# A change to a kernel

A Trainium2 kernel in Tile. Each change is traced through the code before it is run; then its result is given, and at the end why.

## The inputs

From the reference program:

~~~python
D_MODEL = 1024
BATCH = 1
SEQ = 256
DEPTH = 2
MIX_WIDTH = D_MODEL
MLA_HEADS = 8
MLA_V = (MIX_WIDTH // 2) // MLA_HEADS
MLA_NOPE = 64
MLA_ROPE = 32
MLA_Q_LORA = D_MODEL // 4
MLA_KV_LORA = D_MODEL // 8
FOX_HEADS = 8
FOX_HEAD_DIM = (MIX_WIDTH // 2) // FOX_HEADS
FOX_W = FOX_HEADS * FOX_HEAD_DIM
IN_SPLITS = (MLA_Q_LORA, MLA_KV_LORA, MLA_ROPE, FOX_W, FOX_W, FOX_W, FOX_HEADS)
IN_COLS = sum(IN_SPLITS)
Q_BLOCK = 128
ROPE_THETA = 10000.0
D_FF = D_MODEL * 7 // 2
N_EXPERTS = 8
TOP_K = 2
EPS = 1e-6
kernel_name = "hybrid_mla_fox_adaln_moe_trunk"
_drawn_inputs = setup_inputs
def setup_inputs(seed: int = 0) -> dict:
    key = jax.random.key(seed)
    ks = jax.random.split(key, 24)
    L, LD, LM = DEPTH, (DEPTH + 1) // 2, DEPTH // 2
    D, F, E = D_MODEL, D_FF, N_EXPERTS
    def nrm(k, shape, scale):
        return jax.random.normal(k, shape, jnp.float32) * scale
    def gain(k, shape):
        return 1.0 + 0.05 * jax.random.normal(k, shape, jnp.float32)
    positions = (jnp.arange(SEQ, dtype=jnp.int32)[None, :]
                 + jax.random.randint(ks[2], (BATCH, 1), 0, 1024, dtype=jnp.int32))
    return {
        "x": nrm(ks[0], (BATCH, SEQ, D), 1.0),
        "c": nrm(ks[1], (BATCH, D), 1.0),
        "positions": positions,
        "ada_w": nrm(ks[3], (L, D, 6 * D), 0.5 * D ** -0.5),
        "ada_b": nrm(ks[4], (L, 6 * D), 0.02),
        "attn_norm_g": gain(ks[5], (L, D)),
        "w_in": nrm(ks[6], (L, D, IN_COLS), D ** -0.5),
        "q_norm_g": gain(ks[7], (L, MLA_Q_LORA)),
        "w_uq": nrm(ks[8], (L, MLA_Q_LORA, MLA_HEADS * (MLA_NOPE + MLA_ROPE)), MLA_Q_LORA ** -0.5),
        "kv_norm_g": gain(ks[9], (L, MLA_KV_LORA)),
        "w_ukv": nrm(ks[10], (L, MLA_KV_LORA, MLA_HEADS * (MLA_NOPE + MLA_V)), MLA_KV_LORA ** -0.5),
        "fox_forget_b": jax.random.uniform(ks[11], (L, FOX_HEADS), jnp.float32, 1.0, 4.0),
        "mla_out_g": gain(ks[12], (L, MLA_HEADS * MLA_V)),
        "fox_out_g": gain(ks[13], (L, FOX_W)),
        "w_o": nrm(ks[14], (L, MIX_WIDTH, D), MIX_WIDTH ** -0.5),
        "ffn_norm_g": gain(ks[15], (L, D)),
        "dense_w_gate": nrm(ks[16], (LD, D, F), D ** -0.5),
        "dense_w_up": nrm(ks[17], (LD, D, F), D ** -0.5),
        "dense_w_down": nrm(ks[18], (LD, F, D), F ** -0.5),
        "router_w": nrm(ks[19], (LM, D, E), D ** -0.5),
        "moe_w_gate": nrm(ks[20], (LM, E, D, F), D ** -0.5),
        "moe_w_up": nrm(ks[21], (LM, E, D, F), D ** -0.5),
        "moe_w_down": nrm(ks[22], (LM, E, F, D), F ** -0.5),
        "final_norm_g": gain(ks[23], (D,)),
    }
def setup_inputs(seed=0):
    import zlib
    import numpy as np
    out = dict(_drawn_inputs(seed))
    spreads = {}
    factors = {'q_norm_g': 5.492, 'mla_out_g': 2.803, 'fox_out_g': 3.305}
    for name, (base, spread) in spreads.items():
        noise = np.random.default_rng([zlib.crc32(name.encode()), seed]).standard_normal(out[name].shape)
        drawn = base * np.exp(spread * noise) if base else spread * noise
        out[name] = __import__('jax').numpy.asarray(drawn.astype(out[name].dtype))
    for name, factor in factors.items():
        out[name] = (out[name] * factor).astype(out[name].dtype)
    return out
~~~

## The kernel

This version passes the check below. Parts that the changes do not touch are left out, as marked.

~~~python
import math
from collections import deque
from contextlib import ExitStack
from functools import partial
from itertools import islice
import numpy as np
import concourse.bass as bass
import concourse.tile as tile
from concourse import mybir
from concourse.bass import ds
from concourse._compat import with_exitstack
F32 = mybir.dt.float32
# ... lines 13 to 15 left out
U32 = mybir.dt.uint32
AF = mybir.ActivationFunctionType
ALU = mybir.AluOpType
AX = mybir.AxisListType
P = 128
D = 1024
KD = D // P
S = 256
NB = S // P
H = 8
HD = 64
ROPE = 32
FF = 3584
NF = FF // P
E = 8
CH = 7
FC = FF // CH
NFC = FC // P
# ... lines 34 to 38 left out
CAP = P
# ... lines 40 to 42 left out
C_ID, C_FREQ, C_PHASE, C_SIGN, C_TRI, C_ONES, C_IOTA, C_MASK = 0, 128, 129, 130, 132, 260, 388, 516
# ... lines 44 to 64 left out
    def __init__(self, nc_tile, at=0):
        self.tile, self.at, self.last = nc_tile, at, -1
class Stream:
    def __init__(self, nc, sources, pieces, raw_pool, split_pool, fold):
        self.nc, self.sources, self.pieces = nc, sources, pieces
        self.raw_pool, self.fold = raw_pool, fold
# ... lines 71 to 73 left out
        self.raw, self.pool_of, self.bufs = {}, {}, RAW_BUFS
# ... lines 75 to 80 left out
        self.halves, self.held = [], {}
    def extend(self, raws):
        for place in raws:
            self.pool_of[self.loaded] = place
            self.bufs += 1
            self.load()
# ... lines 87 to 110 left out
    def prep(self, lazy=False):
        u, o, n, what = self.pieces[self.next_prep]
        self.load()
        raw = self.raw[u][:, o:o + n]
# ... lines 115 to 122 left out
        else:
            hi = self.place(self.turns, self.prepped, n)
# ... lines 125 to 179 left out
        got, self.ready = self.ready[:n], self.ready[n:]
        assert [len(parts) for parts in got] == [2] * n
        return got if n > 1 else got[0]
    def half(self):
        if not self.rest_of:
            hi, lo = self.get()
# ... lines 186 to 188 left out
def trunk_kernel(ctx: ExitStack, tc: tile.TileContext, x, c, positions, w_early, w_moe, router_w,
                 vecs, ada_b, final_g, consts, out):
    nc = tc.nc
    keep = ctx.enter_context(tc.tile_pool(name="keep", bufs=1))
    raw_pool = ctx.enter_context(tc.tile_pool(name="raws", bufs=RAW_BUFS))
    split_pool = ctx.enter_context(tc.tile_pool(name="splits", bufs=1))
    tiny = ctx.enter_context(tc.tile_pool(name="tiny", bufs=2))
    row_pool = ctx.enter_context(tc.tile_pool(name="rowp", bufs=1))
    acc_pool = ctx.enter_context(tc.tile_pool(name="accs", bufs=1))
    qkv_pool = ctx.enter_context(tc.tile_pool(name="qkv", bufs=1, reuse_waits="tile"))
# ... lines 199 to 202 left out
    def scratch(shape, dtype, name):
        return tiny.tile(shape, dtype, tag="w2", name=name, bufs=4)
    def bank(tag, shape, name):
        return psum.tile(shape, F32, tag=tag, name=name, bufs={"A": 4, "B": 2, "C": 2}[tag])
# ... lines 207 to 212 left out
    x_sb = keep.tile([P, NB, D], F32, name="x_sb")
# ... lines 214 to 224 left out
    nc.sync.dma_start(c_line, bass.AP(tensor=c.tensor, offset=c.offset, ap=[[0, 1], [1, D]]))
# ... lines 226 to 231 left out
    ident = cn[:, C_ID:C_ID + P]
# ... lines 233 to 237 left out
    rows = {}
    def row(src, name, pool, at=0, n=D):
        t = pool.tile([P, n], F32, name=name)
        nc.gpsimd.dma_start(t, bass.AP(tensor=src.tensor, offset=src.offset + at, ap=[[0, P], [1, n]]))
# ... lines 242 to 247 left out
    def fold(w, l, section, k):
        if (l, section) == FIRST:
# ... lines 250 to 252 left out
            at = section * KD + k
# ... lines 254 to 269 left out
        def done():
            def add(hf, ps):
# ... lines 272 to 281 left out
        sources.append((bass.AP(tensor=src[0].tensor, offset=src[0].offset + src[1], ap=[[n, P], [1, n]]), n))
# ... lines 283 to 287 left out
    at = 0
    for parts in early_units():
        at += unit((w_early, at), parts)
    at = {}
    o = 0
    for e in range(E):
        for ch in range(CH):
# ... lines 295 to 308 left out
    halves = (slice(0, 512), slice(512, 1024))
# ... lines 310 to 316 left out
    def row_r(ss, n, name, between=None):
        r = tiny.tile([P, 1], F32, name="r_" + name, bufs=4)
        part = eps
        for i in range(ss.shape[1] - 1):
            m = tiny.tile([P, 1], F32, name="rs_m", bufs=4)
            nc.vector.scalar_tensor_tensor(m, ss[:, i:i + 1], 1.0 / n, part, ALU.mult, ALU.add)
            part = m
# ... lines 324 to 326 left out
        nc.scalar.activation(r, r, AF.Exp, scale=-0.5)
# ... lines 328 to 332 left out
    def turned(src, b, dg, ps, pairs=NATURAL):
# ... lines 334 to 338 left out
        ps = [bank(tag, [P, 2, S], "ps_nt") for tag in "CCBB"]
# ... lines 340 to 368 left out
    def first_modulated_T(ps, hi, lo, steps):
        a = tiny.tile([P, KD], F32, name="a_col")
        k, rest = 0, None
        for n, bring in steps:
# ... lines 373 to 377 left out
            for j in range(n):
                nc.scalar.activation(hf[:, j], ps[(k + j) // 2][:, (k + j) % 2], AF.Identity,
                                     scale=a[:, k + j:k + j + 1], bias=mod[0][:, k + j:k + j + 1])
# ... lines 381 to 385 left out
    def close(l, section, acc, parts, n, table=None, spare=None, pairs=PAIRS, early=0):
        ps = [bank(tag, [P, 2, S], "ps_nt") for tag in ("BCBC" if pairs is PAIRS else "BBCC")]
        rs, dg = [], []
# ... lines 389 to 422 left out
        for part in _two_pi_parts():
# ... lines 424 to 429 left out
    def column_products(hT_hi, hT_lo, ps):
        hi, lo = (x.rearrange("p (k m) -> p k m", k=KD) for x in ws.get())
        for k in range(KD):
            mm3(ps, hi[:, k], lo[:, k], hT_hi[:, k], hT_lo[:, k], k == 0, k == KD - 1)
    def first_products(hT_hi, hT_lo, pss, groups=PAIRS, late=False):
        both = [(ps, *(x.rearrange("p (k m) -> p k m", k=KD) for x in w)) for ps, w in zip(pss, ws.get(len(pss)))]
        for i, ks in enumerate(groups):
            first, last = i == 0, i == len(groups) - 1
# ... lines 438 to 450 left out
    def mixer(l, pool, ps_x, loads=None, steps=None):
# ... lines 452 to 461 left out
        def after():
            ws.idle(2)
            for steps in aside:
                next(steps, None)
        ps_q = bank("A", [P, 2, S], "ps_q")
        ps_k = bank("A", [P, S], "ps_k")
        ps_g = bank("C", [P, S], "ps_g")
        low = [ps_q[:, 0], ps_k, ps_q[:, 1]]
# ... lines 470 to 477 left out
        def forget():
# ... lines 479 to 481 left out
            nc.vector.tensor_scalar(z, ps_g[0:8], vec(l, V_FB, 1)[0:8], None, ALU.add)
            nc.vector.scalar_tensor_tensor(az, z, -1.0, z, ALU.mult, ALU.max)
            nc.vector.tensor_mul(rot[64:P], ps_g[64:P], rope_t[64:P])
            yield
            nc.scalar.activation(az, az, AF.Exp, scale=-1.0)
# ... lines 487 to 491 left out
            nc.vector.tensor_tensor_scan(cum, ones[0:8, 0:1].to_broadcast([8, S]), z, 0.0, ALU.mult, ALU.add)
            yield
            fp, fn = head_rows("fp"), head_rows("fn")
            nc.vector.tensor_scalar(fp, cum, 1.0 / FOX_SCALE, None, ALU.mult)
            nc.vector.tensor_scalar(fn, cum, -1.0 / FOX_SCALE, None, ALU.mult)
# ... lines 497 to 499 left out
        def norm_low_rank():
            yield
            ps_m = bank("B", [P, 2, S], "ps_m")
# ... lines 503 to 507 left out
            for m, n in enumerate((256, 128)):
                nc.scalar.activation(r[:, m], ps_m[:, m], AF.Ln, scale=1.0 / n, bias=eps)
            nc.scalar.activation(r, r, AF.Exp, scale=-0.5)
            yield
            cf = pool.tile([P, 3, S], F32, tag="sq", name="cf", bufs=1)
            for m in range(3):
                nc.vector.scalar_tensor_tensor(cf[:, m], low[m],
                                               vec(l, V_QN + m, 1), r[:, m // 2], ALU.mult, ALU.mult)
            yield
            split(cq_hi, cq_lo, cf)
        first_products(hT_hi, hT_lo, (ps_g, low[0]), *(((range(KD - 1), (KD - 1,)), True) if steps else ()))
        after()
        aside.append(forget())
        for m in range(3):
            if m:
                project(low[m])
            else:
                after()
            nc.scalar.activation(sq[:, m], low[m], AF.Square)
        aside.append(norm_low_rank())
        for dst in (fq, fk):
            for g in range(2):
                ps = bank("A", [P, 2, S], "ps_f")
# ... lines 531 to 533 left out
                nc.scalar.activation(dst[0:64, 4 * g + 1:4 * g + 4:2], ps[64:P], AF.Copy)
# ... lines 535 to 538 left out
        def score(g, h):
            qt, kt, n, sc = (fq, fk, 96, FOX_SCALE) if g else (q, k, 96, MLA_SCALE)
            ps = bank("A", [P, 3 * P], "ps_s")
# ... lines 542 to 544 left out
            mx = tiny.tile([P, NB], F32, name="mx", bufs=3)
            pr = pool.tile([P, 3 * P], F32, tag="pr", name="pr", bufs=3)
            for i, (c0, c1) in enumerate(((0, P), (P, 3 * P))):
                nc.vector.tensor_tensor_reduce(out=sm[:, c0:c1], in0=ps[:, c0:c1],
                                               in1=mask[:, (1 - i) * P:], scale=-sc, scalar=3.0e38,
                                               op0=ALU.add, op1=ALU.min, accum_out=mx[:, i:i + 1])
                nc.scalar.activation(pr[:, c0:c1], sm[:, c0:c1], AF.Exp, scale=-1.0,
# ... lines 552 to 554 left out
        ps_v = [bank("A", [P, 512], "ps_v") for _ in range(NB)]
        for kk in range(4):
            hi, lo = ws.get()
            for j in range(2):
                kd = 2 * kk + j
                for b in range(NB):
                    t = slice(b * P, (b + 1) * P)
                    mm3(ps_v[b], hT_hi[:, kd, t], hT_lo[:, kd, t], hi[:, j * 512:(j + 1) * 512],
                        lo[:, j * 512:(j + 1) * 512], kd == 0, kd == KD - 1)
# ... lines 564 to 566 left out
        for b in range(NB):
            nc.scalar.activation(v[:, 1, b], ps_v[b], AF.Copy)
        if loads:
            loads()
        def latent():
# ... lines 572 to 575 left out
            nc.vector.tensor_copy(k[64:96], rot[64:96, None, :].to_broadcast([32, H, S]))
            for g in range(2):
                hi, lo = ws.get()
                hi = hi.rearrange("p (h k m) -> p h k m", h=4, k=2)
                lo = lo.rearrange("p (h k m) -> p h k m", h=4, k=2)
                for i in range(2):
                    ps = bank("A", [P, 2, S], "ps_uq")
                    h0 = 4 * g + 2 * i
                    for j in range(2):
                        for m in range(2):
                            mm3(ps[:, j], hi[:, 2 * i + j, m], lo[:, 2 * i + j, m], cq_hi[:, m],
                                cq_lo[:, m], m == 0, m == 1)
                    nc.scalar.activation(q[0:64, h0:h0 + 2], ps[0:64], AF.Copy)
                    rq = scratch([P, 2, S], F32, "rq")
                    nc.vector.tensor_mul(rq[64:P], ps[64:P],
                                         rope_t[64:P, None, :].to_broadcast([64, 2, S]))
                    nc.vector.tensor_add(q[64:96, h0:h0 + 2], rq[64:96], rq[96:P])
            hi, lo = ws.get()
            hi = hi.rearrange("p (h m) -> p h m", h=H)
            lo = lo.rearrange("p (h m) -> p h m", h=H)
            for i in range(4):
                ps = bank("A", [P, 2, S], "ps_uk")
                for j in range(2):
                    mm3(ps[:, j], hi[:, 2 * i + j], lo[:, 2 * i + j], cq_hi[:, 2], cq_lo[:, 2], True, True)
                if i % 2:
                    nc.vector.tensor_copy(k[0:64, 2 * i:2 * i + 2], ps[0:64])
                else:
                    nc.scalar.activation(k[0:64, 2 * i:2 * i + 2], ps[0:64], AF.Copy)
            for b in range(NB):
                ps = bank("A", [P, 512], "ps_uv")
                t = slice(b * P, (b + 1) * P)
                mm3(ps.rearrange("p (h d) -> p h d", h=H), cq_hi[:, 2, t], cq_lo[:, 2, t],
                    hi[:, :, 64:P], lo[:, :, 64:P], True, True)
                nc.scalar.activation(v[:, 0, b], ps, AF.Copy)
        onT_hi = pool.tile([P, KD, S], F32R, tag="hi8", name="onT_hi")
        onT_lo = pool.tile([P, KD, S], F32R, tag="lo8", name="onT_lo")
        def turn(g, h):
            pr = prob.pop((g, h))
            ps = bank("B", [P, 3 * P], "ps_t")
            for i in range(3):
                nc.tensor.transpose(ps[:, i * P:(i + 1) * P], pr[:, i * P:(i + 1) * P], ident)
            pt = pool.tile([P, 3 * P], F32, name="pt", bufs=2)
            nc.scalar.activation(pt, ps, AF.Copy)
            probT[g, h] = pt
        def weigh(g, h):
            if h == 0:
                o_ps[g] = [bank("C", [P, 512], "ps_o") for _ in range(NB)]
            pt = probT.pop((g, h))
            d = slice(h * HD, min(h + 2, H) * HD)
# ... lines 625 to 628 left out
        def group_sums(g):
            rec = tiny.tile([P, NB, H], F32, name="rec", bufs=2)
            nc.vector.reciprocal(rec, sums[:, g])
            o_sb[g] = pool.tile([P, NB, 512], F32, name="o_sb")
            for b in range(NB):
                nc.vector.tensor_tensor(o_sb[g][:, b].rearrange("p (h d) -> p h d", h=H),
                                        o_ps[g][b].rearrange("p (h d) -> p h d", h=H),
                                        rec[:, b, :, None].to_broadcast([P, H, HD]), ALU.mult)
            o_dg[g] = []
            for b in range(NB):
                ss = tiny.tile([P, 1], F32, name="ss_o", bufs=4)
                square_sum(o_sb[g][:, b], ss)
                o_dg[g].append(diag(row_r(ss, 512, "o")))
        def group_T(g, between=None):
            ps = [bank("A" if g else "B", [P, 2, S], "ps_nt") for _ in range(2)]
            for b in range(NB):
                turned(o_sb[g], b, o_dg[g][b], ps)
            def high(kk, j):
                i = 4 * g + 2 * kk + j
                nc.scalar.activation(onT_hi[:, i], ps[kk][:, j], AF.Copy, scale=vec(l, V_OUT + i, 1))
            def low(kk, j):
                i = 4 * g + 2 * kk + j
                nc.vector.scalar_tensor_tensor(onT_lo[:, i], ps[kk][:, j], vec(l, V_OUT + i, 1),
                                               onT_hi[:, i].bitcast(F32), ALU.mult, ALU.subtract)
            for kk in range(2):
                for j in range(2):
                    high(kk, j)
                for j in range(2):
                    low(kk, j)
# ... lines 658 to 660 left out
        def out_part(kd, w, b, c, start, stop):
            hi, lo = w
            t = slice(b * P, (b + 1) * P)
            mm3(acc[b][c.start // 512], onT_hi[:, kd, t], onT_lo[:, kd, t], hi[:, c], lo[:, c], start, stop)
        def out_first(kd):
            if not acc:
                acc.extend([bank("A", [P, 512], "ps_w") for _ in range(2)] for _ in range(NB))
            w = ws.get()
            for b in range(NB):
                for hf in range(2):
                    out_part(kd, w, b, halves[hf], kd == 4, False)
# ... lines 672 to 692 left out
        group_T(0, partial(ws.pump, 1, SPLIT_BUFS))
# ... lines 694 to 703 left out
    def dense(l, pool, ps_x):
        hT_hi = pool.tile([P, KD, S], F32R, name="dT_hi")
        hT_lo = pool.tile([P, KD, S], F32R, name="dT_lo")
        modulated_T(l, V_FFN, 4, 3, ps_x, hT_hi, hT_lo)
        acc = [[bank("A", [P, 512], "ps_d") for _ in range(2)] for _ in range(NB)]
        fold_bank[0] = "C"
        gs = {}
        def down(j, w, b, c):
            t = slice(b * P, (b + 1) * P)
            mm3(acc[b][c.start // 512], gs[j][0][:, t], gs[j][1][:, t], w[0][:, c], w[1][:, c], j == 0, j == NF - 1)
        for j in range(NF):
            if j:
                ps = bank("B", [P, 2, S], "ps_gu")
# ... lines 717 to 720 left out
            else:
                ps = bank("B", [P, S], "ps_gu"), bank("C", [P, S], "ps_gu")
                first_products(hT_hi, hT_lo, ps)
                ws.idle(4)
            if 0 < j < NF - LAST + 1:
                w = ws.get()
                for b in range(NB):
                    for hf in range(2):
                        down(j - 1, w, b, halves[hf])
                ws.idle(2)
            if j == NF - 1:
                ws.rest()
            s = pool.tile([P, S], F32, name="silu", bufs=2)
            nc.scalar.activation(s, ps[0], AF.Silu)
            nc.vector.tensor_mul(s, s, ps[1])
            g_hi = pool.tile([P, S], F32R, name="dg_hi", bufs=LAST + 1)
            g_lo = pool.tile([P, S], F32R, name="dg_lo", bufs=LAST + 1)
            split(g_hi, g_lo, s)
            gs[j] = (g_hi, g_lo)
        last = ws.get(LAST)
        ws.settle(True)
        ws.pump(1, need=2)
# ... lines 743 to 750 stand in the diff
        ones16 = outer.tile([P, P], BF16, name="ones16")
        for dst, src in ((ident16, ident), (tri16, tri), (ones16, ones)):
            nc.gpsimd.tensor_copy(dst, src)
        posm = outer.tile([P, NB, E], F32, name="posm")
        gates = outer.tile([P, NB, E], F32, name="gates")
        most = outer.tile([P, 1], I32, name="most")
        bits = outer.tile([P, 1], I32, name="bits")
        powers = outer.tile([P, E], F32, name="powers")
        for e in range(E):
            nc.gpsimd.memset(powers[:, e:e + 1], float(1 << e))
        stretch = outer.tile([P, E], F32, name="stretch")
# ... lines 762 to 767 stand in the diff
        onto = outer.tile([P, P], F32R, name="onto")
        spread = outer.tile([P, P], F32, name="spread")
        for i in range(2):
            nc.gpsimd.tensor_copy(spread[:, i::2], ident[:, i * NARROW:(i + 1) * NARROW])
        nc.gpsimd.tensor_scalar(less, iota, NARROW - 0.5, -float(NARROW), ALU.is_gt, ALU.mult)
        nc.gpsimd.tensor_sub(base, iota, less)
        nc.gpsimd.tensor_scalar(onto[:, NARROW:], ident[:, NARROW:], 0.0, None, ALU.mult)
        nc.gpsimd.tensor_copy(onto[:, :NARROW], ident[:, NARROW:])
        def shift_col(k):
            return mod[l][:, 24 + k:25 + k]
        def by_width(e, wide, narrow, *more):
            with tc.If((held[0] & (1 << e)) == 0) as cmp:
                wide()
            with cmp.Else():
                for steps in (*more, narrow):
                    steps()
        held = []
        back, xe = {}, {}
        def pick(e):
            pk = outer.tile([P, NB, 2, CAP], F32R, name="pick")
            for j in range(2):
# ... lines 789 to 808 stand in the diff
        with tc.tile_pool(name="route", bufs=1, reuse_waits="tile") as pool:
            hT = pool.tile([P, KD, S], F32, name="rT")
            for k in range(KD):
                if k % 4 < 2:
                    nc.vector.tensor_scalar(hT[:, k], ps_x[k // 2][:, k % 2], a[:, k:k + 1],
                                            shift_col(k), ALU.mult, ALU.add)
                else:
                    nc.scalar.activation(hT[:, k], ps_x[k // 2][:, k % 2], AF.Identity,
                                         scale=a[:, k:k + 1], bias=shift_col(k))
            for c in halves:
                for b in range(NB):
                    ps = bank("B" if c.start else "A", [P, 512], "ps_h")
                    for k in range(4):
                        nc.tensor.transpose(ps[:, k * P:(k + 1) * P], hT[:, c.start // P + k, b * P:(b + 1) * P],
                                            ident)
                    split(h_hi[:, b, c], h_lo[:, b, c], ps)
            ps = bank("A", [P, NB, P], "ps_r")
            for b in range(NB):
                for k in range(KD):
                    nc.tensor.matmul(ps[:, b], hT[:, k, b * P:(b + 1) * P], rw[:, k * E:k * E + P],
                                     start=(k == 0), stop=(k == KD - 1))
            fold_bank[0] = "C"
            puts = list(ws.held.pop((l, 5))())
# ... lines 832 to 838 stand in the diff
                nc.vector.max_with_indices(top[:, b], ix[:, b], lg[:, b])
            nc.vector.tensor_copy(ixf, ix[:, :, 0:2])
            nc.vector.tensor_sub(w[:, 0], top[:, :, 1], top[:, :, 0])
            nc.scalar.activation(w[:, 1], w[:, 0], AF.Exp)
            nc.scalar.preload_act_table_set("silu_and_others")
            ws.released = ws.given
            ws.pump(1, lazy=True)
            for j in range(2):
                nc.vector.tensor_tensor(oh[:, j], iota[:, None, 0:E].to_broadcast([P, NB, E]),
                                        ixf[:, :, j:j + 1].to_broadcast([P, NB, E]), ALU.is_equal)
            nc.vector.tensor_add(sel, oh[:, 0], oh[:, 1])
            ps_p = bank("A", [P, 3, E], "ps_p")
# ... lines 851 to 855 left out
            nc.vector.tensor_reduce(most, ps_p[:, 2], axis=AX.X, op=ALU.max)
            nc.vector.scalar_tensor_tensor(posm, ps_p[:, 0:2], 1.0, sel, ALU.add, ALU.mult)
            nc.vector.tensor_scalar(posm, posm, -1.0, None, ALU.add)
            nc.vector.tensor_scalar(stretch, ps_p[:, 2], NARROW + 0.5, 1.0, ALU.is_lt, ALU.add)
            nc.vector.tensor_tensor(slotm, posm, stretch[:, None, :].to_broadcast([P, NB, E]), ALU.mult)
            picked = pick(0)
            pk = next(picked)
            def gating():
                nc.vector.tensor_scalar(w[:, 2], w[:, 1], 1.0, None, ALU.add)
                nc.vector.reciprocal(w[:, 2], w[:, 2])
                nc.vector.tensor_mul(w[:, 3], w[:, 1], w[:, 2])
                of = scratch([P, 2, NB, E], F32, "of")
                for j in range(2):
# ... lines 869 to 874 stand in the diff
            nc.vector.tensor_copy(bits, sums[:, 0:1])
            overflow(l, hT, posm, gating, gates, most, [put.args[-1] for put in puts])
            ws.rest(2)
        with tc.tile_pool(name="moe", bufs=1, reuse_waits="tile") as pool:
            def gather(e, pk):
                xe[e], xe[e + 1] = [], []
                for k0 in range(0, KD, 2):
                    for k in range(k0, k0 + 2):
                        both = pool.tile([P, 2, 2, CAP], F32R, name=f"xe{k}")
                        ps = bank("B", [P, 2, 2, CAP], "ps_g")
                        for i, part in enumerate((h_hi, h_lo)):
                            for b in range(NB):
                                nc.tensor.matmul(ps[:, i], part[:, b, k * P:(k + 1) * P], pk[:, b],
                                                 start=(b == 0), stop=(b == NB - 1))
                        nc.scalar.activation(both, ps.rearrange("p w j s -> p j w s"), AF.Copy)
                        for j in range(2):
                            xe[e + j].append(both[:, j].rearrange("p w s -> p (w s)"))
                    yield
            def wide(e, ps, *sums):
                for k in range(KD):
                    if k % 2 == 0:
                        hi, lo = ws.half()
                        def products(*passes):
                            n = 0
                            for kk in range(k, k + 2):
                                both = xe[e][kk]
                                for part, w in passes:
                                    n += 1
                                    nc.tensor.matmul(ps, both[:, part], w[:, halves[kk % 2]], start=(k == 0 and n == 1),
                                                     stop=(k == KD - 2 and n == 2 * len(passes)))
                        first, second, even = slice(0, CAP), slice(CAP, 2 * CAP), slice(0, 2 * CAP, 2)
                        by_width(e, partial(products, (first, hi), (first, lo), (second, hi)),
                                 partial(products, (even, hi), (even, lo)), *(sums if k == 4 else ()))
                    yield k
            def folded(ps):
                t = pool.tile([P, FC], F32R, name="fold")
                nc.scalar.activation(t, ps, AF.Copy)
                return partial(nc.tensor.matmul, ps, onto, t, start=False, stop=True, skip_group_check=True)
            y_ps, jobs = {}, deque()
            def step():
                job = jobs.popleft() if jobs else None
                if job is not None:
                    job()
            def turn(pend):
                e, ch, act = pend
                g = []
                yield e, ch, g
                if (e, ch) == (E - 1, CH - 1):
                    groups = [(f, f + 2, pool.tile([P, 2, 2, CAP], F32R, name=f"xe{f}")) for f in range(0, NFC, 2)]
                else:
                    groups = [(0, NFC, pool.tile([P, NFC, 2, CAP], F32R, name="g"))]
                for f0, f1, both in groups:
                    n = f1 - f0
                    ps = bank("B", [P, n, P], "ps_gt")
# ... lines 929 to 931 left out
                    by_width(e, partial(turns, ident), partial(turns, spread))
# ... lines 933 to 935 left out
            def down(pend, *sums):
                e, ch, g = pend
                if ch == 0:
                    y_ps[e] = [bank("C", [P, 512], "ps_y") for _ in range(2)]
                for f in range(NFC):
                    hi, lo = ws.half()
                    both = g[f]
                    def products(*passes):
                        first, last = ch == 0 and f == 0, ch == CH - 1 and f == NFC - 1
                        steps = [(n, hf) for n in range(len(passes)) for hf in range(2)]
                        if last:
                            steps.sort(key=lambda s: s[1])
                        for n, hf in steps:
                            part, w = passes[n]
                            nc.tensor.matmul(y_ps[e][hf], both[:, part], w[:, halves[hf]], start=(first and n == 0),
                                             stop=(last and n == len(passes) - 1))
                    first, second, even = slice(0, CAP), slice(CAP, 2 * CAP), slice(0, 2 * CAP, 2)
                    by_width(e, partial(products, (first, hi), (first, lo), (second, hi)),
                             partial(products, (even, hi), (even, lo)), *(sums if f == 1 else ()))
# ... lines 955 to 983 stand in the diff
                ts = [scratch([P, 512], F32, "yt") for _ in range(2)]
                for hf, c in enumerate(halves):
                    nc.vector.tensor_mul(ts[hf], y_ps[e][hf], rows[l, 5][:, c])
                rs = []
                for b in range(NB):
                    ss = tiny.tile([P, 2], F32, name="ss", bufs=4)
                    for hf, c in enumerate(halves):
                        ps = bank("A", [P, 512], "ps_sc")
                        nc.tensor.matmul(ps, bt[:, b * P:(b + 1) * P], ts[hf], start=True, stop=True)
                        xs = x_sb[:, b, c]
                        nc.vector.scalar_tensor_tensor(xs, ps, gates[:, b, e:e + 1], xs, ALU.mult, ALU.add)
                        square_sum(xs, ss[:, hf:hf + 1])
                    rs.append(row_r(ss, D, "x"))
                for b in range(NB):
                    for c in halves:
                        t = scratch([P, 512], F32, "fin")
                        nc.vector.scalar_tensor_tensor(t, x_sb[:, b, c], rs[b], fg[:, c], ALU.mult, ALU.mult)
                        nc.sync.dma_start(o[:, b, c], t)
            pend = None
            ahead = gather(0, pk)
            next(ahead)
# ... lines 1005 to 1011 stand in the diff
                    for k in wide(e, pg):
                        if (e, ch) == (0, 0) and k % 2:
                            next(ahead, None)
                        elif k == 5 and pend is not None:
                            pend, *_ = turn(pend)
                        else:
                            step()
                    add = folded(pg)
                    act = pool.tile([P, FC], F32, name="act")
                    if ch == CH - 2 and e % 2 and e + 1 < E:
                        picked = pick(e + 1)
                        next(picked)
                    pu = bank("A", [P, FC], "ps_up")
                    ahead = gather(e + 1, pk) if ch == CH - 1 and e % 2 and e + 1 < E else iter(())
                    for k in wide(e, pu, add):
                        if k == 4:
                            nc.scalar.activation(act, pg, AF.Silu)
                            if (e, ch) == (E - 1, CH - 1):
# ... lines 1030 to 1034 left out
                    parts = deque([slice(0, FC)])
                    add = folded(pu)
                    within = pend is not None and pend[0] == e and (e, ch) != (E - 1, CH - 1)
                    def product():
                        if parts:
                            if not within:
                                with tc.If((held[0] & (1 << e)) != 0):
                                    add()
                            c = parts.popleft()
                            nc.vector.tensor_mul(act[:, c], act[:, c], pu[:, c])
                    new, turned_ = (e, ch, act), iter(())
                    if (e, ch) == (E - 1, CH - 1):
                        turned_ = turn(new)
                        new = next(turned_)
                        product()
                        product()
                    for f in down(pend, *((add,) if within else ())) if pend is not None else ():
                        if f >= 2:
                            next(turned_, None)
                        if f % 2:
                            product()
                    while parts:
# ... lines 1057 to 1062 stand in the diff
                while jobs:
                    step()
            for _ in turned_:
                pass
            fg = raw_pool.tile([P, RAW], F32, tag="raw", name="fg")[:, :D]
            nc.sync.dma_start(fg, bass.AP(tensor=final_g.tensor, offset=final_g.offset, ap=[[0, P], [1, D]]))
            for _ in down(pend):
                pass
            return last_rows(E - 1, fg)
    def overflow(l, hT, posm, gating, gates, most, late):
        n = nc.values_load(most[0:1, 0:1], min_val=0, max_val=S)
        with tc.If(n > CAP):
            gating()
            more = scratch([P, NB, E], F32, "more")
            nc.vector.scalar_tensor_tensor(more, posm, float(CAP), gates, ALU.is_ge, ALU.mult)
            wall = w_moe.rearrange("(e n) -> e n", e=E)
            def rows_of(e, o, n_):
                return wall[ds(e, 1), o:o + P * n_].rearrange("a (p n) -> p (a n)", p=P)
            with tc.For_i(0, E, 1) as e:
                acc = [[bank("A", [P, 512], "ps_oa") for _ in range(2)] for _ in range(NB)]
                for ch in range(CH):
                    src, o = {}, ch * MOE_CHUNK
                    for parts in moe_units(0, ch):
                        n_ = SPLIT * len(parts)
                        for i, y in enumerate(parts):
                            src[y[0], y[3]] = rows_of(e, o, n_)[:, i * SPLIT:(i + 1) * SPLIT]
                        o += P * n_
                    for f in range(NFC):
                        c = slice(f * P, (f + 1) * P)
                        ps = bank("B", [P, 2, S], "ps_og")
                        for i, g in enumerate("gu"):
                            w = acc_pool.tile([P, KD, P], F32, tag="c_row", name=f"o{g}")
                            for k in range(KD):
                                nc.sync.dma_start(w[:, k], src[g, k // 2][:, halves[k % 2]][:, c])
# ... lines 1097 to 1099 left out
                        s = scratch([P, S], F32, "osilu")
                        nc.scalar.activation(s, ps[:, 0], AF.Silu)
                        nc.vector.tensor_mul(s, s, ps[:, 1])
                        w = acc_pool.tile([P, D], F32, tag="c_row", name="od")
                        nc.sync.dma_start(w, src["d", f])
                        for hf in range(2):
                            for b in range(NB):
                                nc.tensor.matmul(acc[b][hf], s[:, b * P:(b + 1) * P],
                                                 w[:, hf * 512:(hf + 1) * 512],
                                                 start=(ch == 0 and f == 0),
                                                 stop=(ch == CH - 1 and f == NFC - 1))
                for b in range(NB):
                    for hf in range(2):
                        t = scratch([P, 512], F32, "ogated")
                        nc.vector.tensor_add(t, late[hf], rows[l, 5][:, hf * 512:hf * 512 + 512])
                        nc.vector.tensor_mul(t, acc[b][hf], t)
                        xs = x_sb[:, b, hf * 512:hf * 512 + 512]
                        nc.vector.scalar_tensor_tensor(xs, t, more[:, b, ds(e, 1)], xs, ALU.mult,
                                                       ALU.add)
    def gate_row(l, section):
        pool = mixer_pool if section == 2 else row_pool
        rows[l, section] = pool.tile([P, D], F32, tag=f"gate{section}", name=f"gate{section}_{l}")
        nc.sync.dma_start(rows[l, section],
                          bass.AP(tensor=ada_b.tensor, offset=ada_b.offset + l * 6 * D + section * D,
                                  ap=[[0, P], [1, D]]))
    nc.sync.dma_start(vc, vecs)
    ws.load(1)
    nc.sync.dma_start(x_sb, x.rearrange("(b p) d -> p b d", p=P))
    ws.load()
    c_row = acc_pool.tile([P, D], F32, name="c_row")
# ... lines 1130 to 1134 left out
    for hf in range(2):
        ps = bank("A", [P, 512], "ps_c")
        c = slice(hf * 512, hf * 512 + 512)
        nc.tensor.matmul(ps, every, c_line[:, c], start=True, stop=True)
        nc.scalar.activation(c_row[:, c], ps, AF.Copy)
# ... lines 1140 to 1142 left out
    ps_x = turned_x()
# ... lines 1144 to 1153 left out
    steps = [(2, partial(bring, n)) for n in (2, 4, 5)] + [(1, partial(bring, 2)), (1, bring_last)]
    def more_loads():
        nc.sync.dma_start(rw[:, :KD * E], router_w.rearrange("p k e -> p (k e)"))
        gate_row(0, 2)
        gate_row(0, 5)
    with tc.tile_pool(name="mix0", bufs=1, reuse_waits="tile") as pool:
        ps_x, _ = mixer(0, pool, ps_x, more_loads, steps)
    gate_row(1, 2)
    with tc.tile_pool(name="ffn0", bufs=1, reuse_waits="tile") as pool:
        ps_x, _ = dense(0, pool, ps_x)
    gate_row(1, 5)
    ws.widen(acc_pool.tile([P, SPLIT], F32R, tag="acc", name="whi3"))
# ... lines 1166 to 1173 stand in the diff
        out.append(x)
        upto = (i + 1) * len(folds) // len(pieces)
        out += folds[n:upto]
        n = upto
    return out
def ada(l, *sections):
    return [("ada", l, s, k) for s in sections for k in range(KD)]
def early_order():
    order = [("ada", 0, s, k) for k in range(KD) for s in (1, 0)]
    order[14:] = [("ada", 0, 0, KD - 1), ("in", 0, 0, 0), ("ada", 0, 1, KD - 1)]
    order.insert(10, ("in", 0, 0, 3))
    for l in range(DEPTH):
        into = [("in", l, u, m) for u, m in [(0, 3)] + [(u, m) for u in range(4) for m in range(3 + (u > 0))]]
        into = [y for y in into if y not in order]
        low = [("uq", l, 0), ("uq", l, 1), ("ukv", l)]
        wo = [("wo", l, k) for k in (4, 5, 6, 7, 0, 1, 2, 3)]
        if l == 0:
            order += into[:2] + woven(into[2:], ada(0, 4) + ada(0, 3)[:2]) + low + ada(0, 2) + wo[:4] + ada(0, 3)[2:] + wo[4:]
            ffn = []
            for j in range(NF):
                ffn += [("dg", j), ("du", j)]
                if 0 < j < NF - LAST + 1:
                    ffn.append(("dd", j - 1))
            order += woven(ffn, ada(0, 5) + ada(1, 2, 4, 1, 0, 3))
            order += [("dd", NF - LAST + i) for i in range(LAST)]
        else:
            order += into[:4] + woven(into[4:], ada(1, 5)) + low + wo
    return order
def early_units():
    units, half = [], {}
    alone = (("ukv", 0), ("ukv", 1), ("in", 0, 0, 3), ("in", 0, 0, 0), ("ada", 0, 0, KD - 1), ("ada", 0, 1, KD - 1))
    for x in early_order():
        kind = x[0] == "ada"
        if x in alone:
            units.append([x])
        elif kind in half:
            half.pop(kind).append(x)
        else:
            units.append([x])
            half[kind] = units[-1]
    return units
def moe_units(e, ch):
    g, u = ([(w, e, ch, k) for k in range(KD // 2)] for w in "gu")
    d = [("d", e, ch, f) for f in range(NFC)]
    return [w[i:i + 2] for w in (g, u, d) for i in range(0, len(w), 2)]
def moe_order():
    order, prev = [], []
    for e in range(E):
        for ch in range(CH):
            order += [(w, e, ch, k) for w in "gu" for k in range(KD // 2)] + prev
            prev = [("d", e, ch, f) for f in range(NFC)]
    return order + prev
MOE_CHUNK = P * (2 * KD * FC + NFC * D)
def lay_out(inputs):
# ... lines 1228 to 1234 left out
    part = {}
    for l in range(DEPTH):
        a = f["ada_w"][l].reshape(P, KD, 6, D)
        for _, _, s, k in ada(l, *range(6)):
            part["ada", l, s, k] = (a[:, k, s] if s in GATES else
                                    a[:, :, s, k * P:(k + 1) * P] if (l, s) == FIRST else
                                    a[:, :, s, k * P:(k + 1) * P].transpose(2, 0, 1).reshape(P, D))
        w = f["w_in"][l]
        kr = w[:, 384:416]
        misc = np.concatenate([w[:, 1952:1960], np.zeros((D, 56), w.dtype), kr, kr[:, 16:], kr[:, :16]], 1)
        for u, x in enumerate((np.concatenate([w[:, :384], misc], 1), w[:, 416:928], w[:, 928:1440])):
            for m, y in enumerate(stationary(x)):
                part["in", l, u, m] = y
        x = moving(w[:, 1440:1952])
        for m in range(4):
            part["in", l, 3, m] = x[2 * m:2 * m + 2].transpose(1, 0, 2)
        x = f["w_uq"][l].reshape(256, H, 96)
        x = np.concatenate([x, x[:, :, 80:96], x[:, :, 64:80]], 2).reshape(2, P, H, P).transpose(1, 2, 0, 3)
        for g in range(2):
            part["uq", l, g] = x[:, 4 * g:4 * g + 4]
        part["ukv", l] = f["w_ukv"][l]
        for k, y in enumerate(moving(f["w_o"][l])):
            part["wo", l, k] = y
    for name, x in (("dg", stationary(f["dense_w_gate"][0])), ("du", stationary(f["dense_w_up"][0])),
                    ("dd", moving(f["dense_w_down"][0]))):
        for j, y in enumerate(x):
            part[name, j] = y
    for e in range(E):
        for name, x in (("g", f["moe_w_gate"]), ("u", f["moe_w_up"])):
            x = moving(x[0, e])
            for ch in range(CH):
                for k in range(KD // 2):
                    part[name, e, ch, k] = x[2 * k:2 * k + 2, :, ch * FC:(ch + 1) * FC].transpose(1, 0, 2)
        for j, y in enumerate(moving(f["moe_w_down"][0, e])):
            part["d", e, j // NFC, j % NFC] = y
    def joined(units):
        return np.concatenate([np.concatenate([part[x].reshape(P, -1) for x in u], 1).reshape(-1)
                               for u in units])
    w_early = joined(early_units())
    w_moe = joined([u for e in range(E) for ch in range(CH) for u in moe_units(e, ch)])
# ... lines 1275 to 1297 left out
    return {
        "x": f["x"].reshape(S, D), "c": f["c"].reshape(P, KD),
# ... lines 1300 to 1303 left out
def kernel(**inputs):
# ... lines 1305 to 1309 left out
    for name, a in lay_out(inputs).items():
        a = np.ascontiguousarray(a)
        arrays[f"in_{name}_dram"] = a
        args.append(nc.dram_tensor(f"in_{name}_dram", a.shape, mybir.dt.from_np(a.dtype),
                                   kind="ExternalInput").ap())
    args.append(nc.dram_tensor("out_0_dram", (S, D), F32, kind="ExternalOutput").ap())
# ... lines 1316 to 1318 left out
    return r.results[0]["out_0_dram"].reshape(1, S, D)
~~~

## The check

Each version is built for the chip and then run in the instruction-level simulator with its race detector on. The run must end, and the outputs must be finite and agree with the reference within bounds. A version can fail by a data race, a semaphore race, a deadlock, NaN or inf, wrong values, a read of memory that it has not written, or a refusal by the build. The simulator fills memory that was never written with NaN and refuses most reads of bytes that still belong to an earlier tile. Tile gives a tile its slot at its first write; tiles of one tag take their slots in the order in which the code first writes them, while other ready work may be reordered; a deadlock over slots is found when the kernel is built.

## Change 1, to the kernel above

~~~diff
--- before.py
+++ after.py
@@ -743,8 +743,8 @@
         nc.scalar.preload_act_table_set("natural_log_exp_and_others")
         fold_bank[0] = "B"
         return close(l, 5, acc, lambda i, b, c: down(NF - LAST + i, last[i], b, c), LAST, spare=(1, 2), early=LAST - 1)
-    def experts(l, outer, ps_x, rs):
-        h_hi, h_lo = (outer.tile([P, NB, D], F32R, name=f"h_{w}") for w in ("hi", "lo"))
+    def experts(l, outer, dram, ps_x, rs):
+        h_hi, h_lo = (outer.tile([P, NB, D], F32R, tag=f"h_{w}", name=f"h_{w}") for w in ("hi", "lo"))
         a = scale_of(l, V_FFN, 4, outer, "a_moe")
         ident16 = outer.tile([P, P], BF16, name="ident16")
         tri16 = outer.tile([P, P], BF16, name="tri16")
@@ -762,6 +762,10 @@
         slotm = outer.tile([P, NB, E], F32, name="slotm")
         w = outer.tile([P, 4, NB], F32, name="w")
         oh = outer.tile([P, 2, NB, E], F32, name="oh")
+        ixf = outer.tile([P, NB, 2], F32, name="ixf")
+        row_of = outer.tile([P, 2, NB], U32, name="row_of")
+        share = outer.tile([P, 2, NB], F32, name="share")
+        y_rows = dram.tile([(E - 1) * CAP, D], F32, name="y_rows")
         gap(outer, 256)
         less = outer.tile([P, CAP], F32, name="less")
         base = outer.tile([P, CAP], F32, name="base")
@@ -789,20 +793,18 @@
                 for b in range(NB):
                     nc.vector.tensor_scalar(pk[:, b, j], iota, slotm[:, b, e + j:e + j + 1], None, ALU.is_equal)
             yield pk
-            rows_of = []
-            for j in range(2):
+            j = E - 1 - e
+            if j == 1:
                 slot = outer.tile([P, CAP], F32, name="slot")
                 nc.gpsimd.tensor_scalar(slot, less, stretch[:, e + j:e + j + 1], None, ALU.mult)
                 nc.gpsimd.tensor_add(slot, slot, base)
-                pb = outer.tile([P, NB, CAP], F32, name="pickb", bufs=2)
+                pb = outer.tile([P, NB, CAP], F32, name="pickb")
                 for b in range(NB):
                     nc.gpsimd.tensor_scalar(pb[:, b], slot, posm[:, b, e + j:e + j + 1], None, ALU.is_equal)
-                rows_of.append(pb)
-            for j in range(2):
                 ps = bank("B", [P, S], "ps_b")
                 for b in range(NB):
-                    nc.tensor.transpose(ps[:, b * P:(b + 1) * P], rows_of[j][:, b], ident)
-                bt = outer.tile([P, S], F32R if e + j + 1 < E else F32, tag="back", name="back", bufs=3)
+                    nc.tensor.transpose(ps[:, b * P:(b + 1) * P], pb[:, b], ident)
+                bt = outer.tile([P, S], F32, name="back")
                 nc.scalar.activation(bt, ps, AF.Copy)
                 back[e + j] = bt
             yield pk
@@ -832,7 +834,6 @@
             lg = pool.tile([P, NB, E], F32, name="lg")
             top = pool.tile([P, NB, E], F32, name="top")
             ix = pool.tile([P, NB, E], U32, name="ix")
-            ixf = pool.tile([P, NB, 2], F32, name="ixf")
             sel = pool.tile([P, NB, E], BF16, name="sel")
             nc.vector.tensor_copy(lg, ps[:, :, 0:E])
             for b in range(NB):
@@ -869,6 +870,18 @@
                     nc.vector.tensor_tensor(of[:, j], oh[:, j],
                                             w[:, 2 + j, :, None].to_broadcast([P, NB, E]), ALU.mult)
                 nc.vector.tensor_add(gates, of[:, 0], of[:, 1])
+            def rows_and_shares():
+                at = scratch([P, 2, NB, E], F32, "at")
+                nc.vector.tensor_tensor(at, oh, posm[:, None].to_broadcast([P, 2, NB, E]), ALU.mult)
+                pos = tiny.tile([P, 2, NB], F32, name="pos", bufs=1)
+                has = tiny.tile([P, 2, NB], F32, name="has", bufs=1)
+                nc.vector.tensor_reduce(pos, at, axis=AX.X, op=ALU.add)
+                number = ixf.rearrange("p b j -> p j b")
+                nc.vector.tensor_scalar(has, pos, CAP - 0.5, None, ALU.is_lt)
+                nc.vector.scalar_tensor_tensor(has, number, E - 1.5, has, ALU.is_lt, ALU.mult)
+                nc.vector.tensor_mul(share, w[:, 2:4], has)
+                nc.vector.scalar_tensor_tensor(pos, number, float(CAP), pos, ALU.mult, ALU.add)
+                nc.vector.tensor_tensor(row_of, pos, has, ALU.mult)
             sums = scratch([P, E + 1], F32, "bitsum")
             nc.vector.tensor_tensor_reduce(out=sums[:, 1:], in0=stretch, in1=powers, scale=1.0, scalar=1.0 - (1 << E),
                                            op0=ALU.mult, op1=ALU.add, accum_out=sums[:, 0:1])
@@ -955,29 +968,36 @@
                     yield f
                     step()
             def finish(e):
-                bt = back.pop(e)
-                y = {}
-                def gated(hf):
-                    y[hf] = [scratch([P, 512], F32, "yt")]
-                    nc.vector.tensor_mul(y[hf][0], y_ps[e][hf], rows[l, 5][:, hf * 512:hf * 512 + 512])
-                def high(hf):
-                    y[hf].append(scratch([P, 512], F32R, "y_hi"))
-                    nc.scalar.activation(y[hf][1], y[hf][0], AF.Copy)
-                def low(hf):
-                    y[hf].append(scratch([P, 512], F32R, "y_lo"))
-                    nc.vector.tensor_sub(y[hf][2], y[hf][0], y[hf][1].bitcast(F32))
-                def scatter(b, hf):
-                    ps = bank("B", [P, 512], "ps_sc")
-                    t = slice(b * P, (b + 1) * P)
-                    nc.tensor.matmul(ps, bt[:, t], y[hf][1], start=True, stop=False)
-                    nc.tensor.matmul(ps, bt[:, t], y[hf][2], start=False, stop=True)
-                    xs = x_sb[:, b, hf * 512:hf * 512 + 512]
-                    nc.vector.scalar_tensor_tensor(xs, ps, gates[:, b, e:e + 1], xs, ALU.mult, ALU.add)
-                steps = [[partial(f, hf) for f in (gated, high, low)] +
-                         [partial(scatter, b, hf) for b in range(NB)] for hf in range(2)]
-                (g0, h0, l0, *s0), (g1, h1, l1, *s1) = steps
-                return [job for part in ((g0, h0), (l0, g1), s0[:1], s0[1:], (h1,), (l1,), s1[:1], s1[1:])
-                        for job in (*part, None)]
+                adds = []
+                def halved(hf):
+                    t = pool.tile([P, FC], F32R, name="fold")
+                    nc.scalar.activation(t, y_ps[e][hf], AF.Copy)
+                    adds.append(partial(nc.tensor.matmul, y_ps[e][hf], onto, t, start=False, stop=True,
+                                        skip_group_check=True))
+                def added():
+                    with tc.If((held[0] & (1 << e)) != 0):
+                        while adds:
+                            adds.pop(0)()
+                def put(hf):
+                    t = scratch([P, 512], F32, "y_out")
+                    nc.scalar.activation(t, y_ps[e][hf], AF.Copy)
+                    nc.scalar.dma_start(y_rows[e * CAP:(e + 1) * CAP, hf * 512:hf * 512 + 512], t)
+                return [partial(halved, 0), partial(halved, 1), None, added, None, partial(put, 0), partial(put, 1)]
+            def bring_back():
+                got = [outer.tile([P, NB, D], F32, tag=f"h_{w}", name="got") for w in ("hi", "lo")]
+                def gather_rows(j, b):
+                    nc.gpsimd.indirect_dma_start(got[j][:, b], None, y_rows[:, :],
+                                                 bass.IndirectOffsetOnAxis(ap=row_of[:, j, b:b + 1], axis=0))
+                def second(b, c):
+                    nc.scalar.activation(got[1][:, b, c], got[1][:, b, c], AF.Copy, scale=share[:, 1, b:b + 1])
+                def first(b, c):
+                    nc.vector.scalar_tensor_tensor(got[0][:, b, c], got[0][:, b, c], share[:, 0, b:b + 1],
+                                                   got[1][:, b, c], ALU.mult, ALU.add)
+                def onto_x(b, c):
+                    nc.vector.tensor_mul(got[0][:, b, c], got[0][:, b, c], rows[l, 5][:, c])
+                    nc.vector.tensor_add(x_sb[:, b, c], x_sb[:, b, c], got[0][:, b, c])
+                return ([partial(gather_rows, j, b) for b in range(NB) for j in range(2)] + [None] * 6 +
+                        [partial(f, b, c) for b in range(NB) for c in halves for f in (second, first, onto_x)])
             def last_rows(e, fg):
                 o = out.rearrange("(b p) d -> p b d", p=P)
                 bt = back.pop(e)
@@ -1005,7 +1025,7 @@
             next(ahead)
             held.append(nc.tensor.value_load(bits[0:1, 0:1], min_val=0, max_val=(1 << E) - 1))
             next(picked)
-            jobs += [None, None, None, None] + puts + [gating]
+            jobs += [None, None, None, None] + puts + [gating, rows_and_shares]
             for e in range(E):
                 for ch in range(CH):
                     pg = bank("A", [P, FC], "ps_gate")
@@ -1057,6 +1077,8 @@
                         product()
                     if ch == 0 and e:
                         jobs.extend(finish(e - 1))
+                    if (e, ch) == (E - 1, 2):
+                        jobs.extend(bring_back())
                     if ch == CH - 2 and e % 2 and e + 1 < E:
                         pk = next(picked)
                     pend = new
@@ -1166,8 +1188,9 @@
     with tc.tile_pool(name="mix1", bufs=1, reuse_waits="tile") as pool:
         ps_x, rs = mixer(1, pool, ps_x)
     mixer_end.close()
-    with tc.tile_pool(name="ffn1", bufs=1, reuse_waits="tile") as outer:
-        experts(1, outer, ps_x, rs)
+    with (tc.tile_pool(name="ffn1", bufs=1, reuse_waits="tile") as outer,
+          tc.tile_pool(name="rows_out", bufs=1, space=bass.MemoryType.DRAM) as dram):
+        experts(1, outer, dram, ps_x, rs)
 def woven(pieces, folds):
     out, n = [], 0
     for i, x in enumerate(pieces):
~~~

### Trace

**Step 1. The diff, hunk by hunk.**
- `experts` gains `dram`; `h_hi`/`h_lo` get explicit tags `h_hi`, `h_lo` in `outer`.
- `ixf` moves from `route` to `outer`; new `row_of` (U32), `share`, and the DRAM tile `y_rows` of 7·128 = 896 rows by 1024.
- `pick` builds `slot`, `pickb`, `back` only for the expert with `j = E - 1 - e` equal to 1; `pickb` and `back` drop to one slot.
- `rows_and_shares` is new: it writes `at` (tag `w2`), `pos`, `has` (`tiny`), `share`, `row_of`.
- `finish` no longer scatters through PE. It folds `y_ps` (PSUM tag C) through tiles named `fold` in `moe`, copies to `y_out` (tag `w2`), and stores to `y_rows`.
- `bring_back` is new: indirect gathers into `got` (tags `h_hi`, `h_lo`), then scaling and the add into `x_sb`.
- `jobs` gains `rows_and_shares`, and `bring_back()` is queued at (7, 2).
- The caller opens a DRAM pool.

**Step 2. Tags `h_hi`/`h_lo`.** Does `got` take a slot that is still read? The last readers of `h_hi` are the matmuls in `gather`, which is made for e + 1 = 2, 4, 6; the last is made at (5, 6). `got` is first written by `gather_rows`, queued at (7, 2). Both shapes are [P, NB, D] with 4-byte elements, so each slot's size is unchanged. The old readers precede the new writers in program order, so nothing is circular here.

**Step 3. `ixf`, `row_of`, `share`.** `ixf` is written by `nc.vector.tensor_copy(ixf, ix[:, :, 0:2])` in the route block; its new reader runs as a job after `route` has closed, and `outer` is still open then. `oh` and `w` are also in `outer`. `gating` precedes `rows_and_shares` in `jobs`, so `w[:, 2:4]` is written before `tensor_mul(share, w[:, 2:4], has)`.

Values: `oh` is one-hot per choice, so `pos` becomes the token's place in its expert. For expert 6, place 127, `pos` is 6·128 + 127 = 895, the last row of 896. For expert 7, or a place of 128 or more, `has` is 0, the row is 0 and the share is 0. The fp32 product stays below 2^24, where the Trainium skill's VectorE page calls integers exact. All indices lie in bounds.

**Step 4. `pick`.** e takes 0, 2, 4, 6, so j is 7, 5, 3, 1. Only e = 6 builds `back[7]`, the single entry that `last_rows(E - 1, fg)` pops. The removed `back.pop(e)` in `finish` was the only printed consumer of the others. Both yields remain, so `next(picked)` still gives `pk` twice.

**Step 5. `y_rows` coverage.** `finish(e - 1)` is queued for e = 1 to 7 at ch = 0, so experts 0 to 6 are put; each `put` writes 128 rows and 512 columns, and two of them cover the 1024. `bring_back` comes behind in the same deque. Writers and gathers touch one DRAM tile, so their dependency is visible. The row of a narrow expert is also right: even slots leave the high parts in rows 0–63, and `onto` adds rows 64–127 onto them, so place p sits in row p.

**Step 6. The `fold` tiles in `finish`.** Lines:
- `t = pool.tile([P, FC], F32R, name="fold")`, then `nc.scalar.activation(t, y_ps[e][hf], AF.Copy)`, then an appended matmul that reads `t`.
- The returned order is `[partial(halved, 0), partial(halved, 1), None, added, None, ...]`.

How many slots has `fold`? The pool is `tc.tile_pool(name="moe", bufs=1, reuse_waits="tile")` and the call gives no `bufs`, so one. Could the two calls get different tags? Both come from the same line with the same name and the same variable, so the tag is one whichever of the two it is drawn from. `folded` uses the same name and variable too.

By hand at e = 1: the end of (1, 0) extends `jobs` with `finish(0)`. At (1, 1), `for k in wide(e, pg)` gives:
- k = 0: `halved(0)`; ACT copies `y_ps[0][0]` into t0, which takes the `fold` slot.
- k = 1: `halved(1)`; ACT is to copy `y_ps[0][1]` into t1, whose first write needs the `fold` slot.
- k = 2: None.
- k = 3: `added`, an If that holds the matmul on t0 and the matmul on t1.

If older jobs remain in the deque, the four only come later in the same order.

**Step 7. Can t1 ever get its slot?** t0 is released after its last accessor. That is the matmul appended by `halved(0)`, emitted only inside `added`. So t1's copy waits for a matmul in the If. The same If holds the matmul that reads t1, so the block needs t1's copy to have run. A Tile If is scheduled as one unit, so its first matmul cannot be pulled ahead. The cycle is: t1's write → t0's release → the If → t1's write.

Would reordering break it? t0 and t1 share a tag, and t0 is written first. Were the two matmuls outside an If, matmul 0 could run as soon as t0 was there, free the slot and let t1 in; the joint block `while adds: adds.pop(0)()` removes that way out. Does the branch not taken at run time matter? No, because slots are assigned at build for the emitted code.

**Step 8. Contrast with `folded`.** `add = folded(pg)` is consumed at k = 4 of `wide(e, pu, add)`, before `add = folded(pu)` is made. There one tile at a time awaits its matmul, so one slot suffices. The new code is the first to hold two unread `fold` tiles.

**Step 9. Remaining places.** `put` uses ACT for the copy and for the store, which is legal from PSUM and as a HWDGE issue. The indirect gather is issued from GpSimd, where it is allowed. `second`, `first` and `onto_x` read gathered rows in queue order. SBUF growth is a few hundred bytes at most, against some KiB saved on `pickb` and `back`. Whether a hidden line uses the names `pos` or `has` in `tiny` cannot be told from the printed code.

**Step 10. Weighing.** One fault stands out: two live tiles for the single `fold` slot, whose release and need meet in one If block. It holds on every schedule, for every e from 1 to 7, and is met while slots are assigned, before any value is computed. The routing arithmetic, DRAM rows and reuse of `h_hi`/`h_lo` close. The forecast is a slot deadlock found at build.

Verdict before the run: it deadlocks (chance of passing: 4 in 100).

### Result

The version deadlocked.

~~~text
DeadlockException: Deadlock detected!
Tile fold_8220 (needed by I-8221, InstActivation from kernel.py::974) is waiting for a slot of tag 'fold' (without tag= or offset=, a tile's tag is its name) of pool 'moe' (bufs=1); all of that tag's slots are held by fold_8218.
Tile raw177_8297 (needed by I-8298, InstDMACopy from kernel.py::108) is waiting for a slot of tag 'raw' of pool 'raws' (bufs=8); all of that tag's slots are held by raw169_7994, raw170_8024, raw171_8073, raw172_8103, raw173_8137, raw174_8172, raw175_8203, raw176_8242.
If the tiles on a line above must be live at the same time, raise bufs= for their tag or give some of them another tag.
  line 1339, in kernel: with _tile.TileContext(nc) as tc:
~~~

## Trying a fix

Steps 6 and 7 found this: fold_8218 is t0, fold_8220 is t1 at line 974, and tag fold has bufs=1. The raw177_8297 line is likely backlog behind it. Both halves need simultaneous storage; w2 has four slots of that size.

~~~diff
--- before.py
+++ after.py
@@ -971,5 +971,5 @@
                 adds = []
                 def halved(hf):
-                    t = pool.tile([P, FC], F32R, name="fold")
+                    t = scratch([P, FC], F32R, "y_fold")
                     nc.scalar.activation(t, y_ps[e][hf], AF.Copy)
                     adds.append(partial(nc.tensor.matmul, y_ps[e][hf], onto, t, start=False, stop=True,
~~~

Tag w2 has four slots of 512 4-byte elements, so both halves can be live when added reads them, and the two y_out tiles fit beside them. No SBUF is added, and the fold tiles of folded no longer compete. Remaining risks were hidden by the build failure: the indirect gather, and ordering through y_rows. The slot cycle itself should be gone. Chance of passing: 77 in 100.

The patched version passed the check.

The pass confirms that taking both tiles from `scratch` removes the slot cycle, and that the risks the forecast named do not fail the check; nothing ran on a chip. The patch cures the fault for the check. It keeps the whole change, but the two tiles now share the four `w2` slots with `y_out` and the other scratch tiles, and may wait for them. `folded` needs no mend.

## Why change 1 failed

The rule comes from Tile: tiles of one tag share its slots, a slot is freed only after the last accessor of its tile, and an `If` is scheduled as a discrete unit, so a reader inside it cannot run, and free a slot, before everything that the `If` waits for is there.

Before the change, only `folded` used the tag, and each of its matmuls was emitted before the next tile was made.

On a chip. The build stops while the instructions are being ordered, so no program exists and nothing reaches a chip.

The trace in hindsight. Step 7 decided it, on the count of one slot in step 6, and the run bore it out. Step 8's contrast with `folded` holds.

Step 2 is incomplete: `gather`, "which is made for e + 1 = 2, 4, 6", omits `gather(0, pk)`; there are four, and the last is still made at (5, 6), so its close stands.

Step 9 left the names `pos` and `has` open on hidden lines. The patched version keeps both in `tiny` and passes, so they do not fail the check. The second waiting tag, 'raw', was not foreseen.

To carry over. When a helper that makes a tile is called more times than its tag has slots before the stored readers are emitted, count the tiles alive together, above all when their readers sit in one `tc.If`, which Tile schedules as a unit.
